# A change to a kernel

A Trainium2 kernel in Tile. Each change is traced through the code before it is run; then its result is given, and at the end why.

## The inputs

From the reference program:

~~~python
D_MODEL = 1024
BATCH = 1
SEQ = 1024
DEPTH = 1
N_MEM = 256
MIX_WIDTH = D_MODEL
ML_HEADS = 4
ML_WIDTH = MIX_WIDTH // 2
ML_HEAD_DIM = ML_WIDTH // ML_HEADS
ML_CHUNK = 64
ML_CONV = 4
SWA_HEAD_DIM = 64
SWA_WIDTH = MIX_WIDTH - ML_WIDTH
SWA_HEADS = SWA_WIDTH // SWA_HEAD_DIM
SWA_KV_HEADS = SWA_HEADS // 4
SWA_GROUP = SWA_HEADS // SWA_KV_HEADS
SWA_KV_WIDTH = SWA_KV_HEADS * SWA_HEAD_DIM
WINDOW = 128
BLOCK = 128
REL_BUCKETS = 32
REL_MAX_DIST = 128
XA_HEADS = 4
XA_HEAD_DIM = D_MODEL // XA_HEADS
D_FF = 256 * ((8 * D_MODEL // 3 + 255) // 256)
FFN_CONV = 3
ALPHA = (2.0 * DEPTH) ** 0.25
BETA = (8.0 * DEPTH) ** -0.25
EPS = 1e-5
IN_SPLITS = (2 * ML_WIDTH, 3 * ML_WIDTH, 4 * ML_WIDTH, 4 * ML_WIDTH + ML_HEADS, 4 * ML_WIDTH + 2 * ML_HEADS, 4 * ML_WIDTH + 2 * ML_HEADS + SWA_WIDTH, 4 * ML_WIDTH + 2 * ML_HEADS + SWA_WIDTH + SWA_KV_WIDTH)
N_IN = IN_SPLITS[-1] + SWA_KV_WIDTH
kernel_name = "hybrid_mlstm_swa_deepnorm_block"
f32 = jnp.float32
def setup_inputs(seed: int = 0) -> dict:
    key = jax.random.key(seed)
    ks = jax.random.split(key, 24)
    nrm = lambda k, shape, s: jax.random.normal(k, shape, f32) * s
    L = DEPTH
    return {
        'x': nrm(ks[0], (BATCH, SEQ, D_MODEL), 1.0),
        'mem': nrm(ks[1], (BATCH, N_MEM, D_MODEL), 1.0),
        'rel_bias': nrm(ks[2], (REL_BUCKETS, SWA_HEADS), 0.5),
        'w_in': nrm(ks[3], (L, D_MODEL, N_IN), D_MODEL ** -0.5),
        'ml_conv_w': nrm(ks[4], (L, ML_CONV, 2 * ML_WIDTH), ML_CONV ** -0.5),
        'ml_conv_b': nrm(ks[5], (L, 2 * ML_WIDTH), 0.02),
        'ml_i_bias': nrm(ks[6], (L, ML_HEADS), 0.1),
        'ml_f_bias': jnp.linspace(3.0, 6.0, ML_HEADS, dtype=f32)[None, :] + nrm(ks[7], (L, ML_HEADS), 0.1),
        'ml_norm_g': 1.0 + nrm(ks[8], (L, ML_WIDTH), 0.05),
        'swa_sinks': nrm(ks[9], (L, SWA_HEADS), 0.5),
        'w_out': nrm(ks[10], (L, MIX_WIDTH, D_MODEL), BETA * MIX_WIDTH ** -0.5),
        'ln1_g': 1.0 + nrm(ks[11], (L, D_MODEL), 0.05),
        'ln1_b': nrm(ks[12], (L, D_MODEL), 0.02),
        'xa_wq': nrm(ks[13], (L, D_MODEL, D_MODEL), D_MODEL ** -0.5),
        'xa_wkv': nrm(ks[14], (L, D_MODEL, 2 * D_MODEL), D_MODEL ** -0.5),
        'xa_wo': nrm(ks[15], (L, D_MODEL, D_MODEL), BETA * D_MODEL ** -0.5),
        'ln2_g': 1.0 + nrm(ks[16], (L, D_MODEL), 0.05),
        'ln2_b': nrm(ks[17], (L, D_MODEL), 0.02),
        'ffn_w_up': nrm(ks[18], (L, D_MODEL, 2 * D_FF), D_MODEL ** -0.5),
        'ffn_conv_w': nrm(ks[19], (L, FFN_CONV, 2 * D_FF), FFN_CONV ** -0.5),
        'ffn_conv_b': nrm(ks[20], (L, 2 * D_FF), 0.02),
        'ffn_w_down': nrm(ks[21], (L, D_FF, D_MODEL), BETA * D_FF ** -0.5),
        'ln3_g': 1.0 + nrm(ks[22], (L, D_MODEL), 0.05),
        'ln3_b': nrm(ks[23], (L, D_MODEL), 0.02),
    }
def setup_inputs(seed=0):
    import zlib
    import numpy as np
    out = dict(_drawn_inputs(seed))
    spreads = {}
    factors = {'ml_conv_b': 8.0,
     'ml_i_bias': 64.0,
     'ml_norm_g': 6.074,
     'swa_sinks': 23.755,
     'ln1_b': 2.748,
     'ln2_b': 2.716,
     'ffn_conv_b': 6.418,
     'ln3_b': 2.912,
     'rel_bias': 3.546}
    for name, (base, spread) in spreads.items():
        noise = np.random.default_rng([zlib.crc32(name.encode()), seed]).standard_normal(out[name].shape)
        drawn = base * np.exp(spread * noise) if base else spread * noise
        out[name] = __import__('jax').numpy.asarray(drawn.astype(out[name].dtype))
    for name, factor in factors.items():
        out[name] = (out[name] * factor).astype(out[name].dtype)
    return out
~~~

## The kernel

This version passes the check below. Parts that the changes do not touch are left out, as marked.

~~~python
from contextlib import ExitStack
import concourse.bass as bass
import concourse.tile as tile
from concourse import mybir
from concourse._compat import with_exitstack
F32 = mybir.dt.float32
F32R = mybir.dt.float32r
BF16 = mybir.dt.bfloat16
AF = mybir.ActivationFunctionType
ALU = mybir.AluOpType
AX = mybir.AxisListType.X
PSUM = bass.MemoryType.PSUM
P = 128
S = 1024
D = 1024
KT = 8
NM = 256
DFF = 2816
NFT = DFF // P
ALPHA = 2.0 ** 0.25
EPS = 1e-5
NEG = -1.0e30
@with_exitstack
def decoder_layer_kernel(ctx, tc, t, out):
    nc = tc.nc
    MUL, ADD, SUB, MAX, MIN = ALU.mult, ALU.add, ALU.subtract, ALU.max, ALU.min
    const = ctx.enter_context(tc.tile_pool(name="const", bufs=1))
    ctx.enter_context(tc.manual_schedule())
    wp = ctx.enter_context(tc.tile_pool(name="wp", bufs=3))
    act = ctx.enter_context(tc.tile_pool(name="act", bufs=4))
    resp = ctx.enter_context(tc.tile_pool(name="resp", bufs=8))
    sm = ctx.enter_context(tc.tile_pool(name="sm", bufs=4))
    mx = ctx.enter_context(tc.tile_pool(name="mx", bufs=4, space=PSUM))
    stP = ctx
    mo = stP.enter_context(tc.tile_pool(name="mo", bufs=4, space=PSUM))
    eps_c = const.tile([P, 1], F32, name="eps_c")
    nc.vector.memset(eps_c, EPS)
    warm = const.tile([P, 1], F32, name="warm")
    nc.scalar.activation(warm, eps_c, AF.Exp)
    clock = [0.0]
    side = []
    def also(gen, first=0.0):
        side.append([gen, clock[0] + first])
        return side[-1]
    def step_of(task):
        try:
            task[1] = clock[0] + next(task[0])
        except StopIteration:
            side.remove(task)
    def tick(us):
        clock[0] += us
        for task in list(side):
            if clock[0] >= task[1]:
                step_of(task)
    def drain(*tasks):
        tasks = tasks or side
        while any(task in side for task in tasks):
            for task in list(tasks):
                if task in side:
                    step_of(task)
    def then(*gens):
        for g in gens:
            yield from g
    def hi_lo(hi, lo, src):
        nc.scalar.copy(hi, src)
        nc.vector.tensor_tensor(lo, in0=src, in1=hi.bitcast(F32), op=SUB)
    cols = lambda *p: [(p + (j,), "w") for j in range(4)]
# ... lines 68 to 80 left out
    def dram(i):
        ap = t[plan[i][0][0]]
        for j in plan[i][0][1:]:
            ap = ap[j]
        return ap
    def load(n):
        while nraw[0] <= min(n, len(plan) - 1):
            r = nraw[0]
            pool = pools.get(plan[r][1], pools["w"])[0]
            raw = pool.tile([P, 1024], F32, tag="raw", name="raw")
# ... lines 91 to 99 left out
    def stage(n):
        while nsplit[0] <= min(n, len(plan) - 1):
# ... lines 102 to 106 left out
            hi = ph.tile([P, 1024], F32R, tag=th, name=th)
            lo = pl.tile([P, 1024], F32R, tag=tl, name=tl)
            hi, lo = hi[:, :w], lo[:, :w]
            for c in (slice(0, w // 2), slice(w // 2, w)) if i == 0 else (slice(0, w),):
                nc.scalar.copy(hi[:, c], raw[:, c])
            nc.vector.tensor_tensor(lo, in0=raw, in1=hi.bitcast(F32), op=SUB)
            if len(shape) == 3:
# ... lines 114 to 116 left out
    def weights(*key, ahead=1):
        i = used[0]
        assert plan[i][0] == key, (plan[i], key)
        used[0] += 1
        stage(i + ahead)
        return ready.pop(i)
    def mm3(ps, ahi, alo, bhi, blo, start, stop, more=False):
        nc.tensor.matmul(ps, lhsT=ahi, rhs=bhi, start=start, stop=False, skip_group_check=more)
        nc.tensor.matmul(ps, lhsT=ahi, rhs=blo, start=False, stop=False, skip_group_check=more)
        nc.tensor.matmul(ps, lhsT=alo, rhs=bhi, start=False, stop=stop, skip_group_check=more)
    class Split:
        def __init__(self, pool, tag):
            self.t = [[pool.tile([P, 4, 512], F32R, tag=tag, name=f"a{tag}") for _ in range(2)] for _ in range(2)]
        def hi(self, k, c=slice(None)):
            return self.t[k // 4][0][:, k % 4, c]
        def lo(self, k, c=slice(None)):
            return self.t[k // 4][1][:, k % 4, c]
    class Pair:
        def __init__(self, hi, lo):
            self.h, self.l = hi, lo
        def hi(self, k, c=slice(None)):
            return self.h[:, k, c]
        def lo(self, k, c=slice(None)):
            return self.l[:, k, c]
    def proj_cm(ps, key, x, us=0.65):
        whi, wlo = weights(*key, ahead=2)
        for k in range(KT):
            mm3(ps, whi[:, k, :], wlo[:, k, :], x.hi(k), x.lo(k), k == 0, k == KT - 1)
            tick(us)
    def mm_tiles(n):
        return [mo.tile([P, 512], F32, tag="mo", name="ps") for _ in range(n)]
    def proj_tm(key, x, n, done, nt=4, before=None):
# ... lines 149 to 152 left out
        for j, tts in ((0, a), (1, a), (0, b), (1, b), (2, a), (2, b), (3, a), (3, b)):
            if before:
                before(j, tts is a)
            if j not in ws:
                ws[j] = weights(*key, j, ahead=2 if j != 1 else 0)
            elif (j, tts) == (1, b):
                stage(used[0] + 1)
            for tt in tts:
# ... lines 161 to 168 left out
    def norm_steps(y, ln, last=0, nb=0.6, na=1.3, st=None):
        if st is None:
            st = sm.tile([P, 2, 6], F32, tag="st", name="st")
            for i in range(2):
                nc.vector.bn_stats(st[:, i, :], y[:, i * 512:(i + 1) * 512])
        mv = sm.tile([P, 2], F32, tag="mv", name="mv")
        nc.vector.bn_aggr(mv, st.rearrange("p a b -> p (a b)"))
        rs = sm.tile([P, 2], F32, tag="rs", name="rs")
        nc.gpsimd.tensor_tensor(rs[:, 1:2], in0=mv[:, 1:2], in1=eps_c, op=ADD)
        nc.gpsimd.tensor_tensor(rs[:, 0:1], in0=rs[:, 1:2], in1=mhalf[:, 0:1], op=ALU.pow)
        if last:
            for i in range(2):
                v = slice(i * 512, (i + 1) * 512)
                nc.vector.scalar_tensor_tensor(y[:, v], in0=y[:, v], scalar=mv[:, 0:1], in1=ln[:, 0, v], op0=SUB, op1=MUL)
            for i in range(2):
                v = slice(i * 512, (i + 1) * 512)
                nc.vector.scalar_tensor_tensor(y[:, v], in0=y[:, v], scalar=rs[:, 0:1], in1=ln[:, 1, v], op0=MUL, op1=ADD)
                nc.sync.dma_start(out[7 * P:8 * P, v], y[:, v])
        else:
            nm = sm.tile([P, 1], F32, tag="lnm", name="lnm")
            nc.vector.tensor_scalar(nm, mv[:, 0:1], -1.0, None, MUL)
            yield nb
            nc.scalar.activation(y, y, AF.Identity, bias=nm, scale=1.0)
            yield na
            nc.vector.scalar_tensor_tensor(y, in0=y, scalar=rs[:, 0:1], in1=ln[:, 0, :], op0=MUL, op1=MUL)
            nc.gpsimd.tensor_tensor(y, in0=y, in1=ln[:, 1, :], op=ADD)
    def channel_step(y, dst, tt, jj):
        ps = mx.tile([P, 512], F32, tag="mx", name="tps")
        for k in range(4):
            kk = jj * 4 + k
            nc.tensor.transpose(ps[:, k * P:(k + 1) * P], y[:, kk * P:(kk + 1) * P], ident)
        d = (slice(None), slice(None), slice(tt * P, (tt + 1) * P))
        hi_lo(dst.t[jj][0][d], dst.t[jj][1][d], ps.rearrange("p (k c) -> p k c", k=4))
    def channels(tiles, dst, us):
        for tt in range(4):
            for jj in range(2):
                channel_step(tiles[tt], dst, tt, jj)
                yield us
    def mixed(h, dst, us, first=0):
        for tt in range(first, 4):
            channel_step(h_tiles[4 * h + tt], dst, tt, 0)
            yield us
        for g in range(4):
            hi_lo(dst.hi(4 + g), dst.lo(4 + g), swT[h][g // 2][:, g % 2])
            yield us
    def norms(h, ln, us, keep=None):
        for tt in range(4):
            yield from norm_steps(y_t[4 * h + tt], ln)
            if keep is not None:
                nc.gpsimd.dma_start(keep[4 * h + tt], y_t[4 * h + tt])
            yield us - 1.3 - 0.6
    def load_ln(i):
        ln = wp.tile([P, 2, D], F32, tag="ln", name="ln", bufs=1)
        nc.sync.dma_start(ln, t[f"ln{i}"])
        return ln
    stA = ExitStack()
    ca = stA.enter_context(tc.tile_pool(name="ca", bufs=1))
    da = stA.enter_context(tc.tile_pool(name="da", bufs=1))
    ta = stA.enter_context(tc.tile_pool(name="ta", bufs=2))
    dr = stA.enter_context(tc.tile_pool(name="dr", bufs=1, space=bass.MemoryType.DRAM))
    maskb = ca.tile([P, 4, P], BF16, name="maskb")
    nc.vector.memset(maskb, 0.0)
    idle = mx.tile([P, 512], F32, tag="mx", name="idle")
    for _ in range(11):
        nc.tensor.matmul(idle, lhsT=maskb[:, 0, :], rhs=maskb, start=True, stop=True)
    kk = [da.tile([P, 5 * P], F32R, name=f"kk{i}") for i in range(2)]
    klo = [da.tile([P, 5 * P], F32R, name=f"klo{i}") for i in range(2)]
    swv = [da.tile([P, 5, P], F32R, name=f"swv{i}") for i in range(2)]
    halo = da.tile([P, 8, 3], F32, name="halo")
    gat = da.tile([P, 2, 4, 2, 16], F32, name="gat")
    mcol = da.tile([P, 3], F32, name="mcol")
    Cst = da.tile([P, 4, 129], F32, name="Cst")
# ... lines 241 to 244 left out
    def x_raws():
        return [resp.tile([P, 2, 512], F32, tag="res", name="xraw") for j in range(4)]
    def split_x(x, rs, j):
        d = (slice(None), slice(2 * (j % 2), 2 * (j % 2) + 2), slice(None))
        hi_lo(x.t[j // 2][0][d], x.t[j // 2][1][d], rs[j])
    def new_h(h):
        for a in range(2):
            two = resp.tile([P, 2, 512], F32, tag="res", name="ht")
            for b in range(2):
                h_tiles[4 * h + 2 * a + b] = two[:, b, :]
        swT[h] = [resp.tile([P, 2, 512], F32, tag="res", name="swT") for a in range(2)]
    def sw_put(swq, i, ps):
        ks = slice(P, 5 * P)
        for v in range(2):
            a, b = slice(v * 64, v * 64 + 64), slice(64 - v * 64, 128 - v * 64)
            if i < 4:
                nc.scalar.mul(swq[v][a, i, :], ps[a, :], 0.125)
                nc.vector.scalar_tensor_tensor(swq[v][b, i, :], in0=ps[a, :], scalar=0.125,
                                               in1=swq[v][a, i, :].bitcast(F32), op0=MUL, op1=SUB)
            else:
                nc.scalar.copy(kk[v][a, ks], ps[a, :])
                nc.scalar.copy(kk[v][b, ks], ps[a, :])
                nc.vector.tensor_tensor(klo[v][a, ks], in0=ps[a, :], in1=kk[v][a, ks].bitcast(F32), op=SUB)
    def sw_proj(h, x):
        swq = [da.tile([P, 4, 512], F32R, tag=f"swq{v}", name="swq") for v in range(2)]
        if h == 1:
            for z in (*kk, *klo):
                nc.vector.tensor_copy(z[:, 0:P], z[:, 4 * P:5 * P].bitcast(F32))
        for i in (4, 0, 1, 2, 3):
            ps = mm_tiles(1)[0]
            proj_cm(ps, ("w_cm", i), x)
            sw_put(swq, i, ps)
        return swq
    def ta_put(h, tt, ps):
        va = da.tile([P, 4, 129], F32, tag="va", name="va", bufs=5)
        nc.gpsimd.memset(va[:, :, 128:129], 1.0)
        va_t[4 * h + tt] = va
        nc.scalar.copy(va[:, 0, 0:128], ps[:, 0:128])
        hi_lo(swv[0][:, tt + 1, :], swv[1][:, tt + 1, :], ps[:, 128:256])
        for d in range(2):
            nc.vector.tensor_copy(gat[:, :, tt, d, 0:4], ps[:, 256:264].rearrange("p (a b) -> p a b", a=2))
    def tm_a(h, x):
        for z in swv:
            nc.vector.tensor_copy(z[:, 0, :], z[:, 4, :].bitcast(F32))
        proj_tm(("w_ta",), x, 264, lambda tt, ps: ta_put(h, tt, ps))
    def ta_first():
# ... lines 291 to 294 left out
        def fetch(j):
            if j:
                load(j)
            else:
                raw = wp.tile([P, 1024], F32, tag="raw", name="raw")
                raws[0] = (raw[:, :528], (P, 2, 264))
                nraw[0] = 1
            for q in range(2):
                if j == 0:
                    nc.sync.dma_start(raw[:, 264 * q:264 * q + 264], t["w_ta"][0, :, q])
                nc.sync.dma_start(rs[j][:, q], t["xT"][0, j, :, q])
        def split(j):
            stage(j)
            ws.append(weights("w_ta", j, ahead=0))
            for q in range(2):
                hi_lo(x.hi(2 * j + q), x.lo(2 * j + q), rs[j][:, q])
# ... lines 311 to 327 left out
        for tt in range(4):
            ta_put(0, tt, pss[tt])
        return x
    def tm_v(h, x, before=None):
        def done(tt, ps):
            nc.scalar.copy(va_t[4 * h + tt][:, 1:4, 0:128], ps[:, 0:384].rearrange("p (a b) -> p a b", a=3))
        proj_tm(("w_tv",), x, 384, done, before=before)
    def tm_o(h, x, before=None, after=None):
        def done(tt, ps):
            if tt == 2 and after:
                after()
            og = h_tiles[4 * h + tt]
            nc.scalar.activation(og, ps, AF.Tanh, scale=0.5)
            nc.vector.scalar_tensor_tensor(og, in0=og, scalar=1.0, in1=g2, op0=ADD, op1=MUL)
        proj_tm(("w_to",), x, 512, done, before=before)
    def qk_steps(i, ps, dst):
        xc = ta.tile([P, 515], F32, tag="xc", name="xc", bufs=1)
        nc.gpsimd.tensor_copy(xc[:, 0:3], halo[:, i, :])
        nc.scalar.copy(xc[:, 3:515], ps)
        nc.gpsimd.tensor_copy(halo[:, i, :], xc[:, 512:515])
        cv = ta.tile([P, 512], F32, tag="cv", name="cv", bufs=1)
# ... lines 349 to 356 left out
        th = ta.tile([P, 512], F32, tag="th", name="th", bufs=1)
# ... lines 358 to 360 left out
    def qk_proj(h, x):
        qk = [da.tile([P, 4, 512], F32, tag=f"qk{i}", name="qk") for i in range(2)]
        for i in range(8):
            ps = mm_tiles(1)[0]
            proj_cm(ps, ("w_cm", 5 + i), x)
            also(qk_steps(i, ps, qk[i // 4][:, i % 4, :]))
            tick(0)
        return qk
    def swa_logits(h, tt, p, swq):
        kb = 1 if 4 * h + tt == 0 else 0
        kv = p // 2
        lg = mx.tile([P, 2, 256], F32, tag="mx", name="lg")
        lv = lg[:, :, kb * P:]
        for b in range(2):
            g, ts_, ks = (2 * p + b) % 4, slice(tt * P, (tt + 1) * P), slice((tt + kb) * P, (tt + 2) * P)
            nc.tensor.matmul(lv[:, b, :], lhsT=swq[kv][:, g, ts_], rhs=kk[kv][:, ks], start=True, stop=False)
            nc.tensor.matmul(lv[:, b, :], lhsT=swq[kv][:, g, ts_], rhs=klo[kv][:, ks], start=False, stop=True)
        L = ta.tile([P, 2, 257], F32, tag="L", name="L", bufs=3)
        nc.gpsimd.tensor_copy(L[:, :, 256], nsnk[:, 2 * p:2 * p + 2])
        nm = sm.tile([P, 2], F32, tag="nm", name="nm")
        sums = sm.tile([P, 2], F32, tag="ssum", name="ssum")
# ... lines 382 to 387 left out
    def swa_exp(h, tt, p, kb, L, nm, sums):
        for b in range(2):
            Lv = L[:, b, kb * P:257]
            nc.scalar.activation(Lv, Lv, AF.Exp, bias=nm[:, b:b + 1], scale=-1.0, accum_out=sums[:, b:b + 1])
    def swa_norm(h, tt, p, kb, L, nm, sums):
        nc.vector.reciprocal(sums, sums)
        for b in range(2):
            Lv = L[:, b, kb * P:256]
            if b < 0:
                nc.scalar.mul(Lv, Lv, sums[:, b:b + 1])
            else:
                nc.vector.tensor_scalar(Lv, Lv, sums[:, b:b + 1], None, MUL)
        return h, tt, p, kb, L
    def swa_turn(h, tt, p, kb, L):
        tp = mx.tile([P, 2, 2, P], F32, tag="mx", name="tp")
        for m in range(kb, 2):
            for b in range(2):
                nc.tensor.transpose(tp[:, m, b, :], L[:, b, m * P:(m + 1) * P], ident)
        pt = [ta.tile([P, 2, 256], F32R, tag=f"pt{v}", name="pt", bufs=2) for v in range(2)]
        tv = tp.rearrange("p m a b -> p m (a b)")
        hi_lo(pt[0][:, kb:, :], pt[1][:, kb:, :], tv[:, kb:, :])
        return h, tt, p, kb, pt
    def swa_values(h, tt, p, kb, pt):
        pv = mx.tile([P, 2, P], F32, tag="mx", name="pv")
        pf = pv.rearrange("p a b -> p (a b)")
        for m in range(kb, 2):
            cc = tt + m
            mm3(pf, swv[0][:, cc, :], swv[1][:, cc, :], pt[0][:, m, :], pt[1][:, m, :], m == kb, m == 1)
        r = slice(64 * (p // 2), 64 * (p // 2) + 64)
        nc.scalar.copy(swT[h][p % 2][r, :, tt * P:(tt + 1) * P], pv[r])
    def swa(h, swq, us):
        items = [(h, tt, p) for tt in range(4) for p in (0, 2, 1, 3)]
        lg, turned = [], []
        for n in range(len(items) + 4):
            if len(turned) == 2 or n == len(items) + 3:
                swa_values(*turned.pop(0))
            if n > 1 and lg:
                turned.append(swa_turn(*lg.pop(0)[:5]))
            if n >= len(items):
# ... lines 427 to 434 left out
    KC = 0.25 * (P ** -0.5)
    def gates(h, res, us):
        ips = mx.tile([P, 512], F32, tag="mx", name="ips")
        nc.tensor.transpose(ips[:, 0:P], gat[:, 0].rearrange("p a b c -> p (a b c)"), ident)
        nc.tensor.transpose(ips[:, P:2 * P], gat[:, 1].rearrange("p a b c -> p (a b c)"), ident)
        it = ta.tile([P, P], F32, tag="g_i", name="it", bufs=1)
        ft = ta.tile([P, P], F32, tag="g_f", name="ft", bufs=1)
        nc.scalar.activation(it, ips[:, 0:P], AF.Identity, bias=gb[:, 0:1])
        nc.scalar.activation(ft, ips[:, P:2 * P], AF.Identity, bias=gb[:, 1:2])
        e = ta.tile([P, P], F32, tag="g_e", name="e", bufs=1)
# ... lines 445 to 449 left out
        bc = ta.tile([P, P], F32, tag="g_b", name="bc", bufs=1)
        nc.vector.tensor_tensor_scan(bc, one_r, ft, 0.0, MUL, ADD)
        R = ta.tile([P, 4, P], F32, tag="g_R", name="R", bufs=1)
        nc.vector.tensor_tensor(R[:, 0, :], in0=it, in1=bc, op=SUB)
        cm = ta.tile([P, P], F32, tag="g_m", name="cm", bufs=1)
# ... lines 455 to 469 left out
        cps = mx.tile([P, 512], F32, tag="mx", name="cps")
        for q in range(4):
            nc.tensor.transpose(cps[:, q * P:(q + 1) * P], R[:, q, :], ident)
        col = ta.tile([P, 4, 4, 4], F32, tag="g_c", name="col", bufs=2)
# ... lines 474 to 476 left out
        for n, src in enumerate((cm, R[:, 1, :])):
            bd = ta.tile([P, 4, P], F32, tag="qw", name="bd", bufs=1)
            nc.vector.tensor_tensor(bd, in0=src.unsqueeze(1).to_broadcast([P, 4, P]),
                                    in1=delta[:, n, :].unsqueeze(2).to_broadcast([P, 4, P]), op=MUL)
            bs = ta.tile([P, 4, P], F32R, tag=f"bs{n}", name="bs", bufs=1)
            yield 1.3
            nc.scalar.copy(bs, bd)
            yield 1.3
            nc.vector.scalar_tensor_tensor(bs, in0=bs.bitcast(F32), scalar=delta[:, 2, 0:1], in1=bd,
                                           op0=MUL, op1=ADD)
            res.append(bs)
    def mlstm(h, qk, res, us):
        q, k = qk
        for tt in range(4):
# ... lines 491 to 494 left out
            bps = mx.tile([P, 4, P], F32, tag="mx", name="bps")
            nc.tensor.matmul(bps, lhsT=identb, rhs=maskb, start=True, stop=False)
            nc.tensor.matmul(bps, lhsT=selr[:, tt, :], rhs=bds[0], start=False, stop=True)
            E_ = ta.tile([P, 4, P], F32, tag="E", name="E_", bufs=1)
            for hd in range(4):
                nc.scalar.activation(E_[:, hd, :], bps[:, hd, :], AF.Exp, bias=col[:, 0, tt, hd:hd + 1], scale=1.0)
            sps = mx.tile([P, 4, P], F32, tag="mx", name="sps")
            for hd in range(4):
                nc.tensor.matmul(sps[:, hd, :], lhsT=k[:, hd, cs], rhs=q[:, hd, cs], start=True, stop=True)
            wps = mx.tile([P, 4, P], F32, tag="mx", name="wps")
            nc.tensor.matmul(wps, lhsT=selr[:, tt, :], rhs=bds[1], start=True, stop=True)
            qw = ta.tile([P, 4, P], F32, tag="qw", name="qw", bufs=1)
            nc.vector.tensor_tensor(qw, in0=wps, in1=q[:, :, cs], op=MUL)
            dec = sm.tile([P, 4], F32, tag="dec", name="dec")
            nc.vector.tensor_copy(dec, wps[:, :, 127])
            kps = mx.tile([P, 4, P], F32, tag="mx", name="kps")
            for hd in range(4):
                nc.tensor.transpose(kps[:, hd, :], k[:, hd, cs], ident)
            kw = ta.tile([P, 4, P], F32, tag="kw", name="kw", bufs=1)
# ... lines 514 to 516 left out
            hn = ta.tile([P, 4, P], F32, tag="hn", name="hn", bufs=1)
            nvs = []
            for a in range(2):
                np_ = mx.tile([P, 512], F32, tag="mx", name="np_")
                nv = np_[:, 0:258].rearrange("p (a b) -> p a b", a=2)
                for b in range(2):
                    hd = 2 * a + b
                    nc.tensor.matmul(nv[:, b, :], lhsT=qw[:, hd, :], rhs=Cst[:, hd, :], start=True, stop=False)
                    nc.tensor.matmul(nv[:, b, :], lhsT=E_[:, hd, :], rhs=va[:, hd, :], start=False, stop=True)
                nvs.append(nv)
            kvs = []
            for a in range(2) if c < 7 else ():
                kvp = mx.tile([P, 512], F32, tag="mx", name="kvp")
                kvv = kvp[:, 0:258].rearrange("p (a b) -> p a b", a=2)
                for b in range(2):
                    hd = 2 * a + b
                    nc.tensor.matmul(kvv[:, b, :], lhsT=kw[:, hd, :], rhs=va[:, hd, :], start=True, stop=True)
                kvs.append(kvv)
            dn = sm.tile([P, 4], F32, tag="dn", name="dn")
            st = sm.tile([P, 4, 6], F32, tag="mst", name="mst")
            mv = sm.tile([P, 4, 2], F32, tag="mmv", name="mmv")
# ... lines 538 to 545 left out
            d2 = sm.tile([P, 4], F32, tag="d2", name="d2")
# ... lines 547 to 560 left out
    def load_res(h):
        for tt in range(4):
            c = 4 * h + tt
            y_t[c] = resp.tile([P, D], F32, tag="res", name="y")
            nc.sync.dma_start(y_t[c], t["x"][c * P:(c + 1) * P, :])
    def add_res(h, tt, ch, ps):
        yv = y_t[4 * h + tt][:, ch * 512:(ch + 1) * 512]
        nc.vector.scalar_tensor_tensor(yv, in0=yv, scalar=ALPHA, in1=ps, op0=MUL, op1=ADD)
    def out_cols(h, wname, x, ch, before=None):
        proj_tm((wname, ch), x, 512, lambda tt, ps: add_res(h, tt, ch, ps), before=before)
    ident = const.tile([P, P], F32, name="ident")
    nc.gpsimd.dma_start(ident, t["ident"])
    mhalf = const.tile([P, 4], F32, name="mhalf")
    nc.gpsimd.memset(mhalf, -0.5)
    rb = ta.tile([33, 8], F32, tag="rb", name="rb", bufs=1)
    nc.gpsimd.memset(rb, 1.0)
    nc.gpsimd.dma_start(rb[0:32, :], t["rel_bias"])
    oh = ta.tile([33, 384], F32, tag="xc", name="oh", bufs=1)
    nc.gpsimd.dma_start(oh, t["onehot"])
    gb = ca.tile([P, 2], F32, name="gb")
    nc.gpsimd.dma_start(gb, t["gate_b"])
    mlc = ca.tile([P, 8, 5], F32, name="mlc")
    nc.gpsimd.dma_start(mlc, t["ml_conv"])
    nsnk = ca.tile([P, 8], F32, name="nsnk")
    nc.gpsimd.dma_start(nsnk, t["sinks"])
    delta = ca.tile([P, 3, 4], F32, name="delta")
    nc.gpsimd.dma_start(delta, t["delta"])
    g2 = ca.tile([P, 512], F32, name="g2")
    selr = ca.tile([P, 4, P], F32R, name="selr")
# ... lines 590 to 594 left out
    one_r = ca.tile([P, P], F32, name="one_r")
    nc.gpsimd.memset(one_r, 1.0)
    identb = ca.tile([P, P], BF16, name="identb")
# ... lines 598 to 600 left out
    btab = wp.tile([P, 8, 256], F32, tag="ln", name="btab", bufs=1)
    def bias_table():
        ups = mx.tile([P, 512], F32, tag="mx", name="ups")
        nc.tensor.matmul(ups[0:8, 0:384], lhsT=rb, rhs=oh, start=True, stop=True)
        ubs = ta.tile([8, 384], F32, tag="th", name="ubs", bufs=1)
        nc.scalar.copy(ubs, ups[0:8, 0:384])
        us_ = dr.tile([8, 384], F32, name="us")
        nc.gpsimd.dma_start(us_, ubs)
        ud = dr.tile([P, 8, 384], F32, name="ud")
# ... lines 610 to 614 left out
        selw = ta.tile([P, 512], F32, tag="kw", name="selw", bufs=1)
        nc.gpsimd.dma_start(selw, t["sel"])
        nc.gpsimd.dma_start(g2, t["norm_g"])
        yield 8.0
        nc.scalar.copy(selr, selw)
        nc.gpsimd.tensor_scalar(g2, g2, 0.5, None, MUL)
    also(bias_table(), 10.8)
# ... lines 622 to 633 left out
    def turn_x(j, first):
        if (j, first) == (2, True):
            x1.append(Split(act, "A"))
            for i in range(2):
                split_x(x1[0], rs1, i)
    def turn_rest():
        for i in range(2, 4):
            split_x(x1[0], rs1, i)
    tm_o(0, x, before=turn_x, after=turn_rest)
    drain()
    x = x1[0]
    also(mlstm(0, qk, gt0, 6.25))
    new_h(1)
    swq = sw_proj(1, x)
    tm_o(1, x)
    drain()
    tm_a(1, x)
    also(gates(1, gt1, 2.7))
# ... lines 652 to 654 left out
    def turn_h(j, first):
        if (j, first) == (2, True):
            hT.append(Split(act, "A"))
            hT.append(also(mixed(0, hT[0], 1.9)))
    tm_v(1, x, before=turn_h)
    hT, task = hT
    load_res(0)
    also(mlstm(1, qk, gt1, 3.35), 3.0)
    out_cols(0, "w_out", hT, 0, before=lambda j, first: drain(task) if (j, first) == (2, True) else None)
    drain(s1)
    mraw = wp.tile([P, KT, NM], F32, tag="ln", name="mraw", bufs=1)
    nc.sync.dma_start(mraw, t["memT"])
    out_cols(0, "w_out", hT, 1)
    drain()
    stA.close()
    low = ctx.enter_context(tc.tile_pool(name="low", bufs=3))
    pools["y"] = (wp, (wp, "wlo"), (low, "gr"))
    pools["z"] = (wp, (low, "gr"), (low, "gr"))
    fconv = low.tile([P, 2 * NFT, 4], F32, name="fconv", bufs=1)
    low.tile([P, 120], F32, name="pad", bufs=1)
    act2 = ctx.enter_context(tc.tile_pool(name="act2", bufs=8))
    spill = ctx.enter_context(tc.tile_pool(name="spill", bufs=1, space=bass.MemoryType.DRAM))
    nc.sync.dma_start(fconv, t["fconv"])
    stB = ExitStack()
    wm = stB.enter_context(tc.tile_pool(name="wm", bufs=2))
    pools["m"] = (wm, (wm, "whi"), (wm, "wlo"))
    def b_pair(shape, name):
        return Pair(*[act2.tile(shape, F32R, tag="B", name=name) for _ in range(2)])
# ... lines 683 to 691 left out
    for ch in range(2):
        def put(m, ps):
            ns = slice(ch * 512, (ch + 1) * 512)
            hi_lo(Vt.h[:, m, ns], Vt.l[:, m, ns], ps)
        proj_tm(("wv", ch), mem, 512, put, nt=2)
        if ch == 0:
            ln = load_ln(1)
    drain()
    load_res(1)
    x1T = Split(act, "A")
    also(then(norms(0, ln, 5.5), channels(y_t[0:4], x1T, 1.6)), 1.0)
    for ch in range(2):
        out_cols(1, "w_out", hT, ch)
    drain()
    Kt = b_pair([P, KT, NM], "Kt")
    for i in range(0, KT, 2):
        pss = mm_tiles(2)
        for d in range(2):
            proj_cm(pss[d][:, 0:NM], ("wk", i + d), mem, 0.33)
            hi_lo(Kt.h[:, i + d, :], Kt.l[:, i + d, :], pss[d][:, 0:NM])
    drain()
    stB.close()
    tb = stB.enter_context(tc.tile_pool(name="tb", bufs=1))
    also(norms(1, ln, 8.0), 2.0)
    def attend(hd, q2, oT, us):
        pT = tb.tile([P, 2, 2, 512], F32R, tag="pT", name="pT")
        prs = []
        for t2 in range(2):
            lg = mx.tile([P, 2, NM], F32, tag="mx", name="xl")
# ... lines 721 to 725 left out
            nm = sm.tile([P, 2], F32, tag="xnm", name="xnm")
            nc.vector.tensor_reduce(nm, lg, axis=AX, op=MAX, negate=True)
            nc.vector.tensor_scalar(nm, nm, 0.0625, None, MUL)
            pr = tb.tile([P, 2, NM], F32, tag="pr", name="pr", bufs=2)
            su = sm.tile([P, 2], F32, tag="xsu", name="xsu")
            for a in range(2):
                nc.scalar.activation(pr[:, a, :], lg[:, a, :], AF.Exp, bias=nm[:, a:a + 1], scale=0.0625,
                                     accum_out=su[:, a:a + 1])
            prs.append(pr)
            yield 0.65
            nc.vector.reciprocal(su, su)
            for a in range(2):
                nc.vector.tensor_scalar(pr[:, a, :], pr[:, a, :], su[:, a:a + 1], None, MUL)
            yield us - 0.65
        for t2 in range(2):
            tp = mx.tile([P, 2, 2, P], F32, tag="mx", name="xtp")
            for m in range(2):
                for a in range(2):
                    nc.tensor.transpose(tp[:, m, a, :], prs[t2][:, a, m * P:(m + 1) * P], ident)
            cs = slice(t2 * 256, t2 * 256 + 256)
            hi_lo(pT[:, 0, :, cs], pT[:, 1, :, cs], tp.rearrange("p m a b -> p m (a b)"))
            yield us
        for d in range(2):
            kt = 2 * hd + d
            vs = slice(kt * P, (kt + 1) * P)
            ps = mx.tile([P, 512], F32, tag="mx", name="xo")
            for m in range(2):
                mm3(ps, Vt.hi(m, vs), Vt.lo(m, vs), pT[:, 0, m, :], pT[:, 1, m, :], m == 0, m == 1)
            hi_lo(oT.hi(kt), oT.lo(kt), ps)
            yield us
    def queries(xT):
        oT = Split(act2, "B")
        for hd in range(4):
            q2 = []
            for d in range(2):
                ps = mm_tiles(1)[0]
                proj_cm(ps, ("wq", 2 * hd + d), xT)
                q = tb.tile([P, 2, 512], F32R, tag="q2", name="q2", bufs=3)
                hi_lo(q[:, 0, :], q[:, 1, :], ps)
                q2.append(q)
            also(attend(hd, q2, oT, 2.0), 0.7)
        return oT
    def settle(j, first):
        if (j, first) == (3, True):
            drain()
    oT = queries(x1T)
    out_cols(0, "wo", oT, 0, before=settle)
    ln = load_ln(2)
    x1T = Split(act, "A")
    also(channels(y_t[4:8], x1T, 1.6))
    out_cols(0, "wo", oT, 1)
    drain()
    x2d = [spill.tile([P, D], F32, name="x2d") for _ in range(8)]
    also(norms(0, ln, 8.0, x2d), 1.0)
    oT = queries(x1T)
    out_cols(1, "wo", oT, 0, before=settle)
    drain()
    stB.close()
    xt = ctx.enter_context(tc.tile_pool(name="xt", bufs=4, reuse_waits="tile"))
    def parts(pool, tag, bufs):
        return [pool.tile([P, 4, 512], F32R, tag=tag, name="xc", bufs=bufs) for _ in range(2)]
    x0 = Split(act, "A")
    B11, B21 = x0.t
    B22, T1 = parts(act2, "B", 8), parts(act2, "B", 8)
    T2, T3 = parts(xt, "T", 4), parts(xt, "T", 4)
    T4 = []
    also(channels(y_t[0:4], x0, 1.5))
    def turn(src, dst, tt, us=0.8):
        while opened[0] == 2:
            yield 0.3
        opened[0] += 1
        ps = mx.tile([P, 512], F32, tag="mx", name="tps")
        for k in range(4):
            nc.tensor.transpose(ps[:, k * P:(k + 1) * P], src[:, k * P:(k + 1) * P], ident)
        c = slice(tt * P, (tt + 1) * P)
        pv = ps.rearrange("p (k c) -> p k c", k=4)
        yield us
        nc.scalar.copy(dst[0][:, :, c], pv)
        yield us
        nc.vector.tensor_tensor(dst[1][:, :, c], in0=pv, in1=dst[0][:, :, c].bitcast(F32), op=SUB)
        opened[0] -= 1
    K1, K2 = slice(0, 512), slice(512, 1024)
    def sub(dst, x, y, eng=nc.vector):
        eng.tensor_tensor(dst, in0=x, in1=y, op=SUB)
    def column_steps(tt):
        ya, yb = y_t[tt], y_t[4 + tt]
        yield from norm_steps(yb, ln, 0, 2.15, 2.6)
        sub(ya[:, K1], yb[:, K1], ya[:, K1], nc.gpsimd)
        yield 3.4
        nc.sync.dma_start(x2d[4 + tt], yb)
        yield from turn(yb[:, K2], B22, tt)
        sub(yb[:, K1], yb[:, K1], yb[:, K2], nc.gpsimd)
        yield 0.5
        yield from turn(ya[:, K1], T1, tt)
        sub(yb[:, K2], yb[:, K2], ya[:, K1], nc.gpsimd)
        yield 1.5
        yield from turn(yb[:, K1], T3, tt)
        sub(ya[:, K2], ya[:, K2], yb[:, K2], nc.gpsimd)
        yield from turn(yb[:, K2], T2, tt)
        turned.append(tt)
    def last_cols():
        pss = mm_tiles(4)
        ws = []
        for tt in range(4):
            for j in range(4):
                if tt == 0:
                    ws.append(weights("wo", 1, j, ahead=2 if j < 2 else 0))
                if (tt, j) == (1, 0):
                    up_loads(-1)
                for kk in range(2):
                    k, c = 2 * j + kk, slice(tt * P, (tt + 1) * P)
                    mm3(pss[tt], oT.hi(k, c), oT.lo(k, c), ws[j][0][:, kk, :], ws[j][1][:, kk, :], k == 0, k == KT - 1)
                    tick(0.68)
                if (tt, j) in ((3, 0), (3, 1), (3, 2)):
                    next(slots)
            add_res(1, tt, 1, pss[tt])
            columns.append(also(column_steps(tt)))
            tick(0)
    NB = 4
    seq = []
    for i in range(NB):
        seq += [("P1", i), ("P2", i)]
    for i in range(NFT):
        seq += [("P1", i)] if i >= NB else [("P5", i), ("P6", i)] if i == 0 else [("P6", i)]
        if i:
            seq += [("P4", i - 1), ("P3", i - 1)]
        seq += [("P2", i), ("P6", i)] if i >= NB else []
        seq += [("P5", i), ("P7", i)] if i else [("P7", i)]
    seq += [("P4", NFT - 1), ("P3", NFT - 1)]
    where = {s: n for n, s in enumerate(seq)}
    ad = [spill.tile([P, S], F32, name="ad") for _ in range(NFT)]
    blocks, nblk = {}, [0]
    vraw, graw, sums, pairs = {}, {}, {}, {}
    def up_load(d, pool, tag, i, n):
        raw = pool.tile([P, 1024], F32, tag=tag, name="raw")
        nc.sync.dma_start(raw.rearrange("p (a b) -> p a b", a=KT), t["w_up"][n])
        d[i] = raw
    loads = [(where["P1", i] - 4, i, True) for i in range(NB)]
    for i in range(NFT):
        n = (where["P1", i] if i >= NB else min(where["P5", i], where["P6", i])) - 4
        loads += [(n, i, "v"), (n, i, "g")]
    nload = [0]
    def up_loads(n):
        while nload[0] < len(loads) and loads[nload[0]][0] <= n:
            _, i, kind = loads[nload[0]]
            if kind == "g":
                up_load(graw, low, "gr", i, 2 * i)
            else:
                up_load(vraw, wp, "raw", i, 2 * i + 1)
            nload[0] += 1
    def sums_of(p, i):
        if p == "P6":
            s = sums["P6", i] = wp.tile([P, 2, 512], F32, tag="wlo", name="ws")
            sub(s[:, 0], graw[i][:, K1], vraw[i][:, K1])
            nc.vector.tensor_tensor(s[:, 1], in0=graw[i][:, K2], in1=s[:, 0], op=ADD)
        elif p == "P5":
            s = sums["P5", i] = wp.tile([P, 2, 512], F32, tag="wlo", name="ws")
            nc.vector.tensor_tensor(s[:, 0], in0=graw[i][:, K1], in1=graw[i][:, K2], op=ADD)
        elif p == "P3":
            sub(sums["P5", i][:, 1], vraw[i][:, K2], sums["P6", i][:, 1])
    def block(p, i):
        if p in ("P1", "P2"):
            return vraw[i][:, K1 if p == "P1" else K2]
        if p == "P4":
            return graw[i][:, K2]
        return sums["P6" if p in "P7 P6" else "P5", i][:, 1 if p in "P6 P3" else 0]
    upper = []
    def block_hi(p, i):
        n = where[p, i]
        if n < 3 or n >= 2 * NB and p in ("P1", "P2"):
            w = wp.tile([P, 2, 512], F32R, tag="whi", name="blk")
        else:
            if not upper:
                upper.extend(act2.tile([P, 4, 512], F32R, tag="B", name="blk2") for _ in range(2))
            m = nblk[0] % 4
            w = upper[m // 2][:, 2 * (m % 2):2 * (m % 2) + 2]
            nblk[0] += 1
        src = block(p, i)
        nc.scalar.copy(w[:, 0], src)
        blocks[p, i] = (w, src)
    def block_lo(p, i):
        w, src = blocks[p, i]
        sub(w[:, 1], src, w[:, 0].bitcast(F32))
    def slot_steps():
        for n in range(-3, len(seq)):
            up_loads(n + 5)
            if n + 4 < len(seq):
                sums_of(*seq[n + 4])
            if 0 <= n + 3 < len(seq):
                block_hi(*seq[n + 3])
            if 0 <= n + 2 < len(seq):
                block_lo(*seq[n + 2])
            yield n
    slots = slot_steps()
    turned, columns, opened = [], [], [0]
    last_cols()
    def bank(pool, tag):
        return pool.tile([P, 512], F32, tag=tag, name="upp")
    def product(p, i, ps, x, start):
        w = blocks.pop((p, i))[0]
        for k in range(4):
            c = slice(k * P, (k + 1) * P)
            mm3(ps, w[:, 0, c], w[:, 1, c], x[0][:, k], x[1][:, k], start and k == 0, k == 3, True)
            tick(0.68)
    def add(dst, ps, y):
        nc.vector.tensor_tensor(dst, in0=ps, in1=y, op=ADD)
    def wide():
        return resp.tile([P, S], F32, tag="res", name="uc")
    def taps(u, x, i):
        nc.scalar.activation(u, x, AF.Identity, bias=fconv[:, i, 3:4], scale=fconv[:, i, 2:3])
        yield 2.0
        for d in (1, 2):
            nc.vector.scalar_tensor_tensor(u[:, d:S], in0=x[:, 0:S - d], scalar=fconv[:, i, 2 - d:3 - d],
                                           in1=u[:, d:S], op0=MUL, op1=ADD)
    def gated_steps(i, st):
        ug = wide()
        yield from taps(ug, st["c2"], 2 * i)
        uv = wide()
        yield 2.7
        nc.scalar.activation(ug, ug, AF.Gelu_apprx_tanh)
        yield from taps(uv, st["c1"], 2 * i + 1)
        yield 2.7
        nc.vector.tensor_tensor(ug, in0=ug, in1=uv, op=MUL)
        nc.gpsimd.dma_start(ad[i], ug)
    def run_slot(p, i):
        st = pairs.setdefault(i, {})
        early = i < NB
        if p == "P1":
            st["b"] = bank(mo, "mo")
            product(p, i, st["b"], B11, True)
            if early:
                drain(columns[i])
            st["c1"] = wide()
            nc.scalar.copy(st["c1"][:, K2 if early else K1], st["b"])
        elif p == "P2":
            ps = st["b"] if early else bank(mo, "mo")
            product(p, i, ps, B21, not early)
            if early:
                nc.scalar.copy(st["c1"][:, K1], ps)
            else:
                add(st["c1"][:, K1], ps, st["c1"][:, K1])
        elif p == "P6":
            if early:
                st["b"] = bank(mo, "mo")
            product(p, i, st["b"], T2, early)
            if early:
                add(park[:, i % 2, K1], st["b"], st["c1"][:, K2])
            else:
                nc.scalar.copy(st["c1"][:, K2], st["b"])
        elif p == "P5":
            st["c"] = bank(mx, "mx")
            product(p, i, st["c"], T1, True)
        elif p == "P7":
            product(p, i, st["b"], T3, False)
            st["c2"] = wide()
            if early:
                add(st["c2"][:, K2], st["b"], st["c1"][:, K2])
            else:
                nc.scalar.copy(st["c2"][:, K2], st["b"])
            add(st["c2"][:, K2], st["c"], st["c2"][:, K2])
        elif p == "P4":
            product(p, i, st["b"], T4, False)
            if early:
                add(st["c2"][:, K1], st["b"], st["c1"][:, K2])
            else:
                nc.scalar.copy(st["c2"][:, K1], st["b"])
        elif p == "P3":
            product(p, i, st["c"], B22, False)
            add(st["c1"][:, K2], st["c"], park[:, i % 2, K1] if early else st["c1"][:, K2])
            also(gated_steps(i, st), 0.7)
            del pairs[i]
    def last_turns():
        for tt in range(4):
            while tt not in turned:
                yield 0.7
            yield from turn(y_t[tt][:, K2], T4, tt)
            yield 0.5
    order = [(h, j) for h in range(2) for j in range(NFT)]
    draw, dsp = {}, {}
    nd = [0, 0]
    def down_load(n):
        while nd[0] <= min(n, len(order) - 1):
            h, j = order[nd[0]]
            d = wp.tile([P, 1024], F32, tag="raw", name="raw")
            nc.sync.dma_start(d, t["w_down"][j])
            a = low.tile([P, 512], F32, tag="gr", name="araw")
            nc.sync.dma_start(a, ad[j][:, 512 * h:512 * h + 512])
            draw[h, j] = (d, a)
            nd[0] += 1
    def down_split(n):
        while nd[1] <= min(n, len(order) - 1):
            m = nd[1]
            down_load(m + 1)
            d, a = draw.pop(order[m])
            if m == 0:
                w = [wp.tile([P, 1024], F32R, tag="whi", name="dw") for _ in range(2)]
            else:
                w = act2.tile([P, 2, 1024], F32R, tag="B", name="dw")
                w = [w[:, 0], w[:, 1]]
            if m % 2 == 0:
                gated[0] = xt.tile([P, 4, 512], F32R, tag="T", name="ag")
            g = gated[0][:, 2 * (m % 2):2 * (m % 2) + 2]
            hi_lo(g[:, 0], g[:, 1], a)
            hi_lo(*w, d)
            dsp[order[m]] = (g, w)
            nd[1] += 1
    gated = [None]
    def down_mm(ps, h, j, tt, ch, first, last, cols=None):
        g, w = dsp[h, j]
        c = slice(tt * P, (tt + 1) * P)
        v = cols or slice(512 * ch, 512 * ch + 512)
        mm3(ps, g[:, 0, c], g[:, 1, c], w[0][:, v], w[1][:, v], first, last, (h, tt, ch) == (1, 3, 1))
        tick(0.68 if cols is None else 0.34)
    def last_norm(c):
        yield from norm_steps(y_t[c], ln, 0, 0.95, 2.35)
        nc.sync.dma_start(out[c * P:(c + 1) * P, :], y_t[c])
    def res_load(h):
        for tt in range(4):
            c = 4 * h + tt
            y_t[c] = resp.tile([P, D], F32, tag="res", name="y")
            nc.sync.dma_start(y_t[c], x2d[c])
    LAST = 5
    banks = {}
    def open_banks(h, tt):
        pool, tag = (mo, "mo") if tt % 2 == 0 else (mx, "mx")
        for ch in range(2):
            banks[h, tt, ch] = bank(pool, tag)
    def tile_mm(h, j, tts):
        for tt in tts:
            if (h, tt, 0) not in banks:
                open_banks(h, tt)
            for ch in range(2):
                down_mm(banks[h, tt, ch], h, j, tt, ch, j == 0, j == NFT - 1)
    for n, (p, i) in enumerate(seq[:-2]):
        next(slots)
        if n == 0:
            T4 += parts(act2, "B", 8)
            turns = also(last_turns(), 1.0)
        if (p, i) == ("P5", 0):
            drain(*columns)
        if (p, i) == ("P4", 0):
            drain(turns)
        if (p, i) == ("P6", 0):
            park = wp.tile([P, 2, D], F32, tag="ln", name="park", bufs=1)
        run_slot(p, i)
        if i == NFT - 1 and p in ("P6", "P5", "P7"):
            down_split({"P6": 0, "P5": 1, "P7": 2}[p])
    tile_mm(0, 0, (0, 1))
    ln = load_ln(3)
    for j, s in enumerate(seq[-2:], 1):
        next(slots, None)
        run_slot(*s)
        down_split(j + 2)
        tile_mm(0, j, (0, 1))
    drain()
    for j in range(3):
        tile_mm(0, j, (2, 3))
    res_load(0)
    for h in range(2):
        for j in range(0 if h else 3, NFT - LAST):
            down_split(22 * h + j + 2)
            if h and j == 4:
                res_load(1)
            tile_mm(h, j, range(4))
        for tt in range(4):
            c = 4 * h + tt
            final = h == 1 and tt == 3
            st = sm.tile([P, 3, 6], F32, tag="st3", name="st", bufs=1) if final else None
            for j in range(NFT - LAST, NFT):
                if tt == 0:
                    down_split(22 * h + j + 2)
                for ch in range(2):
                    if not final:
                        down_mm(banks[h, tt, ch], h, j, tt, ch, False, j == NFT - 1)
            if final:
                for ch, b in ((1, 0), (0, None), (1, 1)):
                    v = slice(512 * ch, 512 * ch + 512) if b is None else slice(512 + 256 * b, 768 + 256 * b)
                    ps = banks[h, tt, ch][:, slice(0, 512) if b is None else slice(256 * b, 256 * b + 256)]
                    for j in range(NFT - LAST, NFT):
                        down_mm(ps, h, j, tt, ch, False, j == NFT - 1, v)
                    yv = y_t[c][:, v]
                    nc.vector.scalar_tensor_tensor(yv, in0=yv, scalar=ALPHA, in1=ps, op0=MUL, op1=ADD)
                    nc.vector.bn_stats(st[:, ch + (b or 0), :], yv)
                drain()
                drain(also(norm_steps(y_t[c], ln, 1, st=st)))
            else:
                for ch in range(2):
                    add_res(h, tt, ch, banks[h, tt, ch])
                also(last_norm(c))
                tick(0)
_OUT = ((1024, 1024), "float32")
def _layout(inp):
    import numpy as np
    a = {k: np.asarray(v) for k, v in inp.items()}
    def cm(w):
        n = w.shape[1] // 128
        return w.reshape(8, 128, n, 128).transpose(2, 1, 0, 3)
    def tm(w):
        return w.reshape(4, 2, 128, w.shape[1]).transpose(0, 2, 1, 3)
    def tm2(w):
        return np.stack([tm(w[:, :512]), tm(w[:, 512:])])
    def rows(v):
        return np.broadcast_to(v, (128, v.shape[-1]))
    r = {}
    x = a["x"][0]
    r["x"] = x
    r["xT"] = x.T.reshape(4, 2, 128, 2, 512).transpose(3, 0, 2, 1, 4)
    r["memT"] = a["mem"][0].T.reshape(8, 128, 256).transpose(1, 0, 2)
    w = a["w_in"][0]
    sq = w[:, 2056:2568].reshape(1024, 2, 4, 64).transpose(0, 2, 1, 3).reshape(1024, 512)
    r["w_cm"] = np.concatenate([cm(sq), cm(w[:, 2568:2696]), cm(w[:, 0:1024])])
    r["w_ta"] = tm(np.concatenate([w[:, 1024:1152], w[:, 2696:2824], w[:, 2048:2056]], axis=1))
    r["w_tv"] = tm(w[:, 1152:1536])
    r["w_to"] = tm(w[:, 1536:2048])
    r["ml_conv"] = np.concatenate([a["ml_conv_w"][0], a["ml_conv_b"]]).reshape(5, 8, 128).transpose(2, 1, 0)
    gb = np.zeros((4, 2, 16, 2), np.float32)
    gb[:, :, 0:4, 0] = a["ml_i_bias"][0]
    gb[:, :, 0:4, 1] = a["ml_f_bias"][0]
    r["gate_b"] = gb.reshape(128, 2)
# ... lines 1145 to 1175 left out
    large = 16 + (np.log(nf / np.float32(16)) / np.float32(np.log(8.0)) * np.float32(16)).astype(np.int32)
    bucket = np.where(n < 16, n, np.minimum(large, 31))
    valid = (dist >= 0) & (dist < 128)
    oh = np.zeros((33, 384), np.float32)
# ... lines 1180 to 1183 left out
def kernel(**inputs):
# ... lines 1185 to 1190 left out
    for name, a in arrays.items():
        feed[f"in_{name}"] = a
        t[name] = nc.dram_tensor(f"in_{name}", a.shape, mybir.dt.from_np(a.dtype), kind="ExternalInput").ap()
    out = nc.dram_tensor("out_0", _OUT[0], F32, kind="ExternalOutput").ap()
# ... lines 1195 to 1199 left out
~~~

## The check

Each version is built for the chip and then run in the instruction-level simulator with its race detector on. The run must end, and the outputs must be finite and agree with the reference within bounds. A version can fail by a data race, a semaphore race, a deadlock, NaN or inf, wrong values, a read of memory that it has not written, or a refusal by the build. The simulator fills memory that was never written with NaN and refuses most reads of bytes that still belong to an earlier tile. Tile gives a tile its slot at its first write; tiles of one tag take their slots in the order in which the code first writes them, while other ready work may be reordered; a deadlock over slots is found when the kernel is built. The race detector takes semaphore waits and drains, with what follows from them, as order. Queue order serves between TensorE's matmuls and transposes, except in the row-tile case below; on another engine it does not order a compute instruction's write after an earlier compute instruction's read, whatever the distance. It also counts as data races, when nothing orders them, two engines on one PSUM bank and 32-partition quadrant, reads included; two matmuls from different row tiles of one tiling mode into one bank and quadrant; and two Pool instructions in which different Q7 cores both read or both write the same 16 partitions, the cores being counted from each operand's start partition. A wait on an engine's compute instruction covers its earlier compute instructions. Most reads of SBUF or PSUM bytes last written under another tensor's name are refused, padding included.

## Change 1, to the kernel above

~~~diff
--- before.py
+++ after.py
@@ -810,8 +810,8 @@
     def column_steps(tt):
         ya, yb = y_t[tt], y_t[4 + tt]
         yield from norm_steps(yb, ln, 0, 2.15, 2.6)
-        sub(ya[:, K1], yb[:, K1], ya[:, K1], nc.gpsimd)
         yield 3.4
+        sub(ya[:, K1], yb[:, K1], ya[:, K1])
         nc.sync.dma_start(x2d[4 + tt], yb)
         yield from turn(yb[:, K2], B22, tt)
         sub(yb[:, K1], yb[:, K1], yb[:, K2], nc.gpsimd)
@@ -842,15 +842,12 @@
             columns.append(also(column_steps(tt)))
             tick(0)
     NB = 4
-    seq = []
-    for i in range(NB):
-        seq += [("P1", i), ("P2", i)]
-    for i in range(NFT):
-        seq += [("P1", i)] if i >= NB else [("P5", i), ("P6", i)] if i == 0 else [("P6", i)]
-        if i:
-            seq += [("P4", i - 1), ("P3", i - 1)]
+    seq = [(p, i) for i in (0, 1) for p in ("P1", "P2")] + [("P1", 2), ("P1", 3), ("P2", 2)]
+    seq += [("P5", 0), ("P6", 0), ("P2", 3), ("P7", 0), ("P6", 1), ("P4", 0), ("P3", 0), ("P5", 1), ("P7", 1)]
+    for i in range(2, NFT):
+        seq += [("P6" if i < NB else "P1", i), ("P4", i - 1), ("P3", i - 1)]
         seq += [("P2", i), ("P6", i)] if i >= NB else []
-        seq += [("P5", i), ("P7", i)] if i else [("P7", i)]
+        seq += [("P5", i), ("P7", i)]
     seq += [("P4", NFT - 1), ("P3", NFT - 1)]
     where = {s: n for n, s in enumerate(seq)}
     ad = [spill.tile([P, S], F32, name="ad") for _ in range(NFT)]
@@ -860,9 +857,9 @@
         raw = pool.tile([P, 1024], F32, tag=tag, name="raw")
         nc.sync.dma_start(raw.rearrange("p (a b) -> p a b", a=KT), t["w_up"][n])
         d[i] = raw
-    loads = [(where["P1", i] - 4, i, True) for i in range(NB)]
+    loads = [(min(where["P1", i], 2 * i) - 4, i, True) for i in range(NB)]
     for i in range(NFT):
-        n = (where["P1", i] if i >= NB else min(where["P5", i], where["P6", i])) - 4
+        n = where["P1", i] - 4 if i >= NB else max(min(where["P5", i], where["P6", i]) - 4, where["P2", i] + 3)
         loads += [(n, i, "v"), (n, i, "g")]
     nload = [0]
     def up_loads(n):
@@ -892,7 +889,7 @@
     upper = []
     def block_hi(p, i):
         n = where[p, i]
-        if n < 3 or n >= 2 * NB and p in ("P1", "P2"):
+        if n < 3 or n > 7 and p in ("P1", "P2"):
             w = wp.tile([P, 2, 512], F32R, tag="whi", name="blk")
         else:
             if not upper:
@@ -947,14 +944,25 @@
         yield 2.7
         nc.vector.tensor_tensor(ug, in0=ug, in1=uv, op=MUL)
         nc.gpsimd.dma_start(ad[i], ug)
+    def finish(tt):
+        while columns[tt] in side:
+            for task in columns:
+                if task in side:
+                    step_of(task)
     def run_slot(p, i):
         st = pairs.setdefault(i, {})
-        early = i < NB
-        if p == "P1":
+        early = 2 <= i < NB
+        if p == "P1" and i < 2:
+            st["b"] = bank(mo, "mo")
+            product(p, i, st["b"], B11, True)
+        elif p == "P2" and i < 2:
+            st["a"] = bank(mo, "mo")
+            product(p, i, st["a"], B21, True)
+        elif p == "P1":
             st["b"] = bank(mo, "mo")
             product(p, i, st["b"], B11, True)
             if early:
-                drain(columns[i])
+                finish(i)
             st["c1"] = wide()
             nc.scalar.copy(st["c1"][:, K2 if early else K1], st["b"])
         elif p == "P2":
@@ -1061,6 +1069,12 @@
         if n == 0:
             T4 += parts(act2, "B", 8)
             turns = also(last_turns(), 1.0)
+        if (p, i) in (("P1", 2), ("P1", 3)):
+            finish(i - 2)
+            st = pairs[i - 2]
+            st["c1"] = wide()
+            nc.scalar.copy(st["c1"][:, K1], st["b"])
+            add(st["c1"][:, K1], st["a"], st["c1"][:, K1])
         if (p, i) == ("P5", 0):
             drain(*columns)
         if (p, i) == ("P4", 0):
~~~

### Trace

1. Hunks in order.
   - `column_steps`: the subtraction into `ya[:, K1]` moves after `yield 3.4` and from Pool to Vector.
   - `seq`: the first 26 slots are reordered, which moves `where`.
   - `loads`: new trigger formulas for `vraw` (tag "raw", 3 slots) and `graw` (tag "gr", 3 slots).
   - `block_hi`: `n >= 2 * NB` becomes `n > 7`.
   - `finish`: a new helper that steps all columns. `early` becomes 2 and 3 only. For i < 2, P1 goes to `st["b"]` and P2 to `st["a"]`, both in pool `mo` (4 banks).
   - Main loop: before ("P1",2) and ("P1",3), `c1` of pair i-2 is made from both banks.

2. The order by index: 0 P1,0; 1 P2,0; 2 P1,1; 3 P2,1; 4 P1,2; 5 P1,3; 6 P2,2; 7 P5,0; 8 P6,0; 9 P2,3; 10 P7,0; 11 P6,1; 12 P4,0; 13 P3,0; 14 P5,1; 15 P7,1; 16 P6,2; 17 P4,1; 18 P3,1; 19 P5,2; 20 P7,2; 21 P6,3; 22 P4,2; 23 P3,2; 24 P5,3; 25 P7,3; 26 P1,4; and so on. Each pair still has its seven products, and the tail is unchanged, so `seq[:-2]` and `seq[-2:]` still fit.

3. Algebra for i = 0, 1. `c1[K1]` = b + a = P1 + P2. P6 has `start` equal to `early`, which is False, so it adds onto P1 in `st["b"]`. `c1[K2]` = P1+P6. P7 adds, and `c2[K2]` = P1+P6+P7 plus bank `c` (P5). P4 gives `c2[K1]`, and P3 adds P5+P3 to `c1[K2]`. This is the route that i >= 4 already took. For i = 2, 3 the old early route remains, and `park[:, i % 2, K1]` gets halves 0 and 1. Values agree.

4. Does P6,0 find its accumulation bits? P1,0 opened bank b0 with `start` at k == 0. By the Trainium skill's PSUM page, a later matmul without the first flag adds where the bits stand, and, transposes of 1- or 2-byte elements apart, only another first flag in that bank clears them. The copy of b0 on Scalar changes no bits. This closes.

5. Are there enough `mo` banks? Live at index 3: b0, a0, b1, a1, all four. Before index 4, `add(st["c1"][:, K1], st["a"], ...)` is the last read of a0, so b2 can have that bank. Before index 5, a1 frees for b3. b2 ends after P2,2 (index 6), b3 after P2,3 (index 9), b0 after index 12. P6,2 at 16 needs one bank and has a choice.

6. Does that hold only if slots come from a free set rather than by strict rotation? Under rotation b2 would wait for b0, which ends at index 12, behind it on TensorE. The old code answers: its first `wide()` came while `y_t[0]`, the oldest of the eight "res" tiles, was still awaited by `last_turns`, and P2,0 rewrote the bank that the copy into that `wide()` read. With rotation the old version would have hung. Slots are taken from whatever is free, so step 5 stands.

7. "res" slots. Eight y tiles are live. c1(0) follows `finish(0)`, c1(2) follows `finish(2)`, c1(1) follows `finish(1)`, c1(3) follows `finish(3)`. Each finished column releases its `yb`, so the number of `wide()` tiles never exceeds the releases. c2(0) at index 10 needs a `ya`. `last_turns` runs from index 0, and after `finish(3)` in index 5 all of `turned` is set; indices 6 to 9 give about 10.9 us of ticks against about 3.4 per turn. Its first transposes are issued well before.

8. Can `finish` spin for ever on `opened[0] == 2`? Holders of the two places are columns and at most one `last_turns`. `finish` steps every column, so a column holding a place gives it up. It closes.

9. Loads. Triggers: v0 -4, v1 -2, v2 0, v3 1; then pair 0 at max(3, 4) = 4, pair 1 at max(7, 6) = 7, pair 2 at 12, pair 3 at 17, pair 4 at 22. The list ascends. `up_loads(n + 5)` reloads pair 0 at n = -1, pair 1 at 2, pair 2 at 7, pair 3 at 12. The last upper-half use by `block_hi` of P2,i is at n = -2, 0, 3, 6, each earlier than its reload, and `block_lo` keeps its own `src`. `sums_of` runs at n = 3 (P5,0), 4 (P6,0), 7 (P6,1), 12 (P6,2), each after its load.

10. Does a reload block the sync queue into a cycle? The second v1 load (n = 2) needs the raw slot of v2, whose last reader is now `block_lo` of P2,2 at n = 4 (formerly 3). The store `nc.sync.dma_start(x2d[4 + tt], yb)` of column 3 may sit behind that load. The Pool line `sub(yb[:, K1], ...)` waits for the store, and later turns on Vector wait for Pool. A cycle needs such a Vector line before `block_lo(6)`.

11. Times in steps of 0.68, with column 0 starting at 0 and columns 5.44 apart. Column 3 starts at 16.32, which is also where index 0 begins. Its store comes after 2.72 + 2.72 + 3.4 = 8.84, at 25.16 or later. n = 2 begins at 21.76 and n = 4 at 27.2. Column 3's Pool subtraction comes after two yields of 0.8, each rounded to 1.36, at 27.88 or later, beyond the `block_lo(6)` issued at the start of n = 4. `finish(0)` also runs after `next(slots)`. Column 2's store is at 19.72, ahead of the n = 2 load; it sits behind the pair 0 reload, which needs `block_lo(3)` at 19.04. No cycle; by these bounds the margin is at least one tick.

12. Second v2 load at n = 7 needs v3's slot, freed by `block_lo(9)` in the same step. Between them Vector runs `sums_of(P6,1)`, whose loads are ahead in the queue, and Scalar runs `block_hi(10)`. Neither needs the blocked load, and all x2d stores were issued by index 5.

13. Block buffers. Indices 3 to 8 use the four parts of `upper`; index 7 reuses the part of index 3, and `block_hi(7)` comes at n = 4 after that product. Any block written at n reuses one at index n-1 or less. P2,3 (index 9, `n > 7`) takes "whi", where index 0 is long consumed. "wlo": P5,0, P6,0 and P6,1 hold three; P5,1 at n = 10 follows P6,0's last read (`sums_of` P3,0 at n = 9), and P6,2 at n = 12 follows P5,0's at n = 11.

14. The moved subtraction: Vector, all SBUF fp32 from partition 0, elementwise in place, so both inputs start in one quadrant. Its `yb` comes from Pool's add, a dependency that Tile tracks. `channels` reads `ya` well before, and the T1 turn and the `yb[:, K2]` subtraction come after. In column 3 it waits on a Pool add issued at 21.76, ahead of any Pool line that waits on column 3's store. It closes.

15. Operands completed in time? B11 and B21 are untouched. T1 and T2 are complete after `finish(3)` and `finish(2)`, before indices 7 and 8; T3 likewise before 10; T4 by `drain(turns)` at P4,0. `park` is first written at P6,2 and read at P3,2 in the same half.

16. No fault found. The riskiest new access is b2 in the bank of a0 while b0 and b1 stay open, closed by the `add` of `st["a"]` before P1,2. Next is the sync-queue wait of step 11, which passes by at least one tick. The forecast is a pass.

Verdict before the run: it passes the check (chance of passing: 80 in 100).

### Result

The version passed the check. It also gave the right result on a Trainium2 chip.

## Why change 1 passed

A near version deadlocked:

~~~text
DeadlockException: Deadlock detected!
Tile raw_6998 (needed by I-6999, InstDMACopy from kernel.py::858) is waiting for a slot of tag 'raw' (without tag= or offset=, a tile's tag is its name) of pool 'wp' (bufs=3); all of that tag's slots are held by raw_6851, raw_6980, raw_6982.
If the tiles on a line above must be live at the same time, raise bufs= for their tag or give some of them another tag.
  line 1209, in kernel: with tile.TileContext(nc) as tc:
~~~

From that version to this one:

~~~diff
--- before.py
+++ after.py
@@ -860,5 +860,5 @@
     loads = [(min(where["P1", i], 2 * i) - 4, i, True) for i in range(NB)]
     for i in range(NFT):
-        n = (where["P1", i] if i >= NB else min(where["P5", i], where["P6", i])) - 4
+        n = where["P1", i] - 4 if i >= NB else max(min(where["P5", i], where["P6", i]) - 4, where["P2", i] + 3)
         loads += [(n, i, "v"), (n, i, "g")]
     nload = [0]
~~~

The weakest place is the second load of `vraw[0]`. `up_load` rebinds `d[i]`, and `slot_steps` calls `up_loads(n + 5)` before `block_hi(*seq[n + 3])`. The block of ("P2", 0), index 1, is made at n = -2, so the rebinding must come later.

`max(min(where["P5", i], where["P6", i]) - 4, where["P2", i] + 3)` gives pair 0 max(3, 4) = 4, so its reload comes at n = -1. By then `blocks[p, i] = (w, src)` holds the old tile, and `block_lo` uses that `src`.

The near version gives 3, hence n = -2. `block_hi` of ("P2", 0) then reads the new tile, which has no slot. Of the three "raw" slots, the first goes to v3 once v0's last read, now `block_lo` of index 0, is done. v1, v2 and v3 likely are `raw_6851`, `raw_6980` and `raw_6982`. v1 is released only after later `block_hi` copies, which stand on Scalar behind the copy that waits for `raw_6998`. That is the cycle.

The `max` alters pair 0 alone: pairs 1 to 3 keep 7, 12 and 17. In the kernel before the change, `where["P5", 0]` was 8, so the shorter formula already gave 4. The deciding rule, a rebinding ahead of the last read by name, comes from the code; the message names the tile that waits and the three that hold the slots, and the cycle between them is read from the code.

The trace in hindsight. The forecast was right. One statement in step 1 is false: not all of the first 26 slots are reordered. Only indices 5 to 9 of `seq` differ from the old order, and from index 10 on the two are the same. 

Step 9 decided it: it puts the `block_hi` of P2,0 at n = -2 and the pair 0 reload at n = -1, and notes that `block_lo` keeps its own `src`. It did not say that one trigger less would put the reload in the same step, ahead of `block_hi`.

Step 6 rested on inference about how slots are given out; the message's wording, "all of that tag's slots are held by", fits it. Step 11's margin is settled for this schedule: no deadlock arose in the build. What a later store would do is not run.

To carry over. When a slot order is shortened and loads are triggered from it, check for each reused name that the reload which rebinds it is issued after the last block read through that name, counting the order of calls inside one step.
